# A change to a kernel

A Trainium2 kernel in raw Bass. Each change is traced through the code before it is run; then its result is given, and at the end why.

## The inputs

From the reference program:

~~~python
D_MODEL = 1024
BATCH = 1
SEQ = 256
DEPTH = 1
CHUNK = 64
Q_BLOCK = 128
EPS = 1e-6
DIFF_HEADS = 8
DIFF_DH = 64
DIFF_W = DIFF_HEADS * 2 * DIFF_DH
CH_HEADS = 8
CH_DH = 64
CH_W = CH_HEADS * CH_DH
CH_LEFT = 8
REL_CLIP = 128
PEER_HEADS = 8
PEER_NKEYS = 128
PEER_NEXP = PEER_NKEYS * PEER_NKEYS
PEER_DKEY = 128
PEER_TOPK = 16
PEER_BLOCK = 128
IN_SIZES = (DIFF_W, DIFF_W, DIFF_W, CH_W, CH_W, CH_W, D_MODEL, D_MODEL)
IN_COLS = sum(IN_SIZES)
IN_SPLITS = tuple(int(s) for s in np.cumsum(IN_SIZES)[:-1])
D_MIX = D_MODEL
D_LRU = D_MIX // 2
LRU_BLOCKS = 8
LRU_BLOCK = D_LRU // LRU_BLOCKS
CONV_WIDTH = 4
LRU_C = 8.0
N_HEADS = 8
N_KV_HEADS = 2
GQA_GROUP = N_HEADS // N_KV_HEADS
HEAD_DIM = (D_MIX - D_LRU) // N_HEADS
D_ATTN = N_HEADS * HEAD_DIM
WINDOW = 128
BLOCK_Q = 128
D_FF = 2816
RMS_EPS = 1e-6
D_IN = 2 * D_LRU + (N_HEADS + 2 * N_KV_HEADS) * HEAD_DIM
MASK_VALUE = -1e30
_drawn_inputs = setup_inputs
def setup_inputs(seed=0):
    out = dict(first_inputs(seed))
    for name, value in second_inputs(seed + 1).items():
        if name != "x":
            out[name + "_2"] = value
    return out
def setup_inputs(seed=0):
    import zlib
    import numpy as np
    out = dict(_drawn_inputs(seed))
    spreads = {}
    factors = {'b_gate': 8.0,
     'diff_lk1': 2.829,
     'diff_lq2': 2.92,
     'diff_subln_w': 4.194,
     'chunk_rel_bias': 5.658,
     'norm2_w': 8.0,
     'peer_wq': 2.976,
     'peer_keys': 2.977,
     'peer_u': 3.327,
     'peer_v': 2.956,
     'conv_b_2': 3.366,
     'b_rg_2': 42.749,
     'b_ig_2': 22.072,
     'sinks_2': 2.871,
     'ffn2_post_g_2': 3.737}
    for name, (base, spread) in spreads.items():
        noise = np.random.default_rng([zlib.crc32(name.encode()), seed]).standard_normal(out[name].shape)
        drawn = base * np.exp(spread * noise) if base else spread * noise
        out[name] = __import__('jax').numpy.asarray(drawn.astype(out[name].dtype))
    for name, factor in factors.items():
        out[name] = (out[name] * factor).astype(out[name].dtype)
    return out
~~~

## The kernel

This version passes the check below. Parts that the changes do not touch are left out, as marked.

~~~python
import numpy as np
import concourse.bass as bass
import concourse.mybir as mybir
from contextlib import ExitStack
F32 = mybir.dt.float32
F32R = mybir.dt.float32r
BF16 = mybir.dt.bfloat16
I32 = mybir.dt.int32
U32 = mybir.dt.uint32
ALU = mybir.AluOpType
ACT = mybir.ActivationFunctionType
AX = mybir.AxisListType
P = 128
T = 256
TT = T // P
D = 1024
KD = D // P
EPS = 1e-6
HEADS = 8
SUB = 64
PEER_H, NKEY, TOPK = 8, 128, 16
# ... lines 22 to 29 left out
RING = 4
AHEAD = RING - 1
_sizes = [("qk", 12), ("vd", 4), ("vc", 2), ("gate", 8), ("bd", 4), ("bc", 2), ("out", 4),
          ("wq", 4), ("pu", 64), ("pv", 64), ("gu1", 22), ("dn1", 11), ("in2", 7), ("wo", 4),
          ("gu2", 22), ("dn2", 11)]
CH = {}
NCH = 0
for _name, _n in _sizes:
    CH[_name] = NCH
# ... lines 39 to 41 left out
           ("in2", 7), ("gu2", 22)]
UN = {}
_n0 = 0
# ... lines 45 to 50 stand in the diff
GROUPS = T // GT
NORMS = ["norm1_w", "norm2_w", "final_norm_w", "ffn1_pre_g_2", "ffn1_post_g_2", "mix_pre_g_2",
         "g_attn", "mix_post_g_2", "ffn2_pre_g_2", "ffn2_post_g_2"]
def build_program(nc, A, out):
    ctx = ExitStack()
    with ctx:
        def sem(name):
            return ctx.enter_context(nc.semaphore(name))
        def sb(name, shape, dt=F32, at=ctx):
            return at.enter_context(nc.sbuf_tensor(name, shape, dt))
# ... lines 61 to 63 left out
        resid = sb("resid", [P, TT, D])
        xh = sb("xh", [P, KD, T], F32R)
        xl = sb("xl", [P, KD, T], F32R)
        wb = sb("wb", [P, 2, D])
# ... lines 68 to 78 left out
        ssq = sb("ssq", [P, TT])
        var = sb("var", [P, TT])
        nw_i = sb("nw_i", [P, TT], I32)
        nw_a = sb("nw_a", [P, TT])
        nw_b = sb("nw_b", [P, TT])
        rstd = sb("rstd", [P, TT])
        st = ExitStack()
        y = sb("y", [P, TT, D], at=st)
        junk = sb("junk", [P, D], at=st)
# ... lines 88 to 148 left out
        y_again = sb("y_again", [P, TT, D], at=st)
        junk_again = sb("junk_again", [P, D], at=st)
# ... lines 151 to 173 left out
        o2 = sb("o2", [P, TT, 4, P], at=st1)
# ... lines 175 to 189 left out
        hidden = nc.dram_tensor("hidden", (NKEY // 2, P, 2 * T), F32, kind="Internal").ap()
        acc = ctx.enter_context(nc.psum_tensor("acc", [P, 4, 512], F32))
        ub = ctx.enter_context(nc.psum_tensor("ub", [P, 2, 512], F32))
        mb = ctx.enter_context(nc.psum_tensor("mb", [P, 2, 512], F32))
# ... lines 194 to 196 left out
        c_done = sem("c_done")
        u_free = sem("u_free")
        c_read = sem("c_read")
        t_in = sem("t_in")
        t_ps = sem("t_ps")
        t_high = sem("t_high")
        t_low = sem("t_low")
        wb_in = [sem(f"wb_in{k}") for k in range(2)]
# ... lines 205 to 210 stand in the diff
        rb_ok = sem("rb_ok")
        keys_in = sem("keys_in")
        keys_go = sem("keys_go")
# ... lines 214 to 238 left out
        spill = [sem(f"spill{k}") for k in range(4)]
        fetch = [sem(f"fetch{k}") for k in range(4)]
        pool_go = sem("pool_go")
# ... lines 242 to 246 left out
        hd_g = sem("hd_g")
        hd_m = sem("hd_m")
        a_h = sem("a_h")
        a_l = sem("a_l")
# ... lines 251 to 262 left out
        la_e = sem("la_e")
        m2_ok = sem("m2_ok")
        mu_ok = sem("mu_ok")
# ... lines 266 to 272 stand in the diff
            return range(2 * j, 2 * j + 2)
        block = ctx.enter_context(nc.Block())
# ... lines 275 to 280 stand in the diff
                sp.wait_ge(w_low, c - RAW + 1)
                sp.dma_start(raw[:, slot, :],
                             stream[bass.ds(c, 1)].rearrange("a p n -> p (a n)")).then_inc(raw_in[slot], 16)
            pairs = (NCH - RAW) // 2
            with sp.Fori(0, pairs) as i:
                for j in range(2):
# ... lines 287 to 298 stand in the diff
                a = A[NORMS[n]]
                w = a.shape[1]
                pool.dma_start(wb[:, n % 2, 0:w], a.to_broadcast([P, w])).then_inc(wb_in[n % 2], 16)
# ... lines 302 to 311 left out
            pool.dma_start(lq[:, :, :], A["lq"].to_broadcast([P, 4 * SUB])
                           .rearrange("p (a b) -> p a b", a=4)).then_inc(par1, 16)
            pool.dma_start(subw[:, :], A["subln"].to_broadcast([P, P])).then_inc(par1, 16)
            pool.dma_start(bgate[:, :], A["b_gate"]).then_inc(par1, 16)
            pool.dma_start(rb[:, :, :], A["rel"]).then_inc(rb_in, 16)
# ... lines 317 to 328 left out
            pool.dma_start(keysT[:, :, :], A["keys"]).then_inc(keys_in, 16)
            pool.tensor_copy(iota8[:, :, :], iota[:, :, None].to_broadcast([P, NKEY, GT])
                             ).then_inc(iota_ok, 1)
# ... lines 332 to 358 stand in the diff
                n = i * 4 + (16 * q + j)
                if not (isinstance(n, int) and n + 4 >= 64):
                    load(n + 4, j)
                if isinstance(n, int):
                    if n + 2 < 64:
                        if (n + 2) % 16 == 0:
                            pool.wait_ge(g_sb, GROUPS * ((n + 2) // 16 + 1))
                        mp = (n + 2) % 32
                        gated(n + 2, (j + 2) % 4, slice(2 * mp, 2 * mp + 2))
# ... lines 368 to 374 stand in the diff
                    value_step(q, 3, j)
            for n in range(3, 6):
# ... lines 377 to 382 left out
            pool.dma_start(cols[:, :, :], A["cols"]).then_inc(par2, 16)
            pool.dma_start(sinkb[:, :, :], A["sinks"].to_broadcast([P, 8])
                           .rearrange("p (a b) -> p a b", a=4)).then_inc(par2, 16)
            pool.wait_ge(pool_c, 2 + 2)
            for g, name in enumerate(("w_rg", "w_ig")):
                for r in range(2):
                    pool.dma_start(bd[SUB * r:SUB * r + SUB, g, :, SUB * r:SUB * r + SUB],
                                   A[name][r]).then_inc(par2, 16)
# ... lines 391 to 398 left out
        def _(act):
            def split(c, slot):
                act.wait_ge(raw_in[slot % RAW], arrived(c, slot))
                if not isinstance(c, int) or c >= RING:
                    act.wait_ge(c_done, c - RING + 1)
                act.copy(wh[:, slot, :], raw[:, slot % RAW, :]).then_inc(w_high, 1)
            def arrived(c, slot):
                return ((c - slot % RAW) // RAW) * 16 + 16 if isinstance(c, int) else \
                    (c - slot % RAW) * (16 // RAW) + 16
            def ahead(c):
                if isinstance(c, int) and c + AHEAD < NCH:
                    split(c + AHEAD, (c + AHEAD) % RING)
            def ahead_at(c, cmod):
                split(c + AHEAD, (cmod + AHEAD) % RING)
            nt = [0]
            def transposed(dh, dl, tiles, to=0):
                for g in range(tiles // 2):
                    act.wait_ge(t_ps, nt[0] + 1)
                    act.copy(dh[:, to + 2 * g:to + 2 * g + 2, :],
                             acc[:, g, :].rearrange("p (a b) -> p a b", a=2)).then_inc(t_high, 1)
                    nt[0] += 1
            def read_acc(dst, stage, banks=4):
                act.wait_ge(c_done, CH[stage] + dict(_sizes)[stage])
                for b in range(banks):
# ... lines 423 to 431 stand in the diff
                act.copy(qkT[:, 2 * j:2 * j + 2, :],
                         ub[:, j % 2, :].rearrange("p (a b) -> p a b", a=2)).then_inc(u_free, 1)
            with act.Fori(1, 3) as i:
                for j in range(4):
                    ahead_at(i * 4 + j, j)
                    act.wait_ge(c_done, i * 4 + (j + 1))
                    act.copy(qkT[:, bass.ds(i * 8 + 2 * j, 2), :],
# ... lines 439 to 441 left out
            read_acc(vd, "vd")
            for c in range(CH["vc"], CH["vc"] + 2):
                ahead(c)
            read_acc(vc, "vc", banks=2)
            act.wait_ge(par1, 48)
            with act.Fori(0, 2) as i:
                for j in range(4):
                    ahead_at(i * 4 + (CH["gate"] + j), CH["gate"] + j)
                    act.wait_ge(c_done, i * 4 + (CH["gate"] + j + 1))
                    for k in range(2):
                        last = act.activation(gate[:, bass.ds(i * 8 + (2 * j + k), 1), :],
                                              ub[:, j % 2, k * T:k * T + T].rearrange("p (a b) -> p a b", a=1),
                                              ACT.Sigmoid, bias=bgate[:, bass.ds(i * 8 + (2 * j + k), 1)])
# ... lines 455 to 457 left out
            def attention(count, n0, sb_, pb_, pt_, mx_, r_, rr_, blocks_of, out_of, sink=False):
                def exps(n):
# ... lines 460 to 462 left out
                    for r in range(2):
                        act.activation(pb_[:, b, r, 0:nk], sb_[:, b, r, 0:nk], ACT.Exp,
                                       bias=mx_[:, b, r:r + 1], scale=-1.0,
                                       accum_out=r_[:, b, r:r + 1]).then_inc(at_ex, 1)
# ... lines 467 to 478 left out
                def output(n):
                    act.wait_ge(at_o, n0 + n + 1)
                    parts, dst = out_of(n)
                    w = P // parts
                    for r in range(parts):
                        last = act.activation(dst[:, r * w:r * w + w], mb[:, n % 2, r * w:r * w + w],
                                              ACT.Copy, scale=rr_[:, n % 4, r:r + 1])
# ... lines 486 to 497 left out
                      (2, oc[:, n % 2, (n - 16) // 2, :]))
            transposed(odh, odl, KD)
# ... lines 500 to 506 stand in the diff
                act.wait_ge(c_done, CH["wq"] + u + 1)
                act.copy(pqT[:, 2 * u:2 * u + 2, :],
                         ub[:, (UN["wq"] + u) % 2, :].rearrange("p (a b) -> p a b", a=2)).then_inc(u_free, 1)
            for n in range(4):
                tt, k = n // 2, n % 2
                act.wait_ge(sk_ps, n + 1)
                for s in range(2):
                    last = act.copy(sc12[:, tt, 4 * k:4 * k + 4, s, :],
                                    acc[:, 2 * k + s, :].rearrange("p (a b) -> p a b", a=4))
                last.then_inc(sk_sb, 1)
            CU, CV = CH["pu"], CH["pv"]
            def hidden_step(n, nmod):
                ahead_at(n + CU, CU + nmod)
                act.wait_ge(c_done, n + (CU + 1))
                if not isinstance(n, int) or n >= 4:
                    act.wait_ge(spill[nmod % 4], (n - nmod % 4) * 4)
                act.activation(hid[:, nmod % 4, :, :].rearrange("p a b -> p (a b)"), ub[:, nmod % 2, :],
                               ACT.Gelu).then_inc(hd_g, 1)
            for n in range(TOPK_U):
                hidden_step(n, n)
                for tt in range(TT):
# ... lines 528 to 530 left out
                    if n == min(16 * tt + 17, TOPK_U - 1):
                        act.wait_ge(ix_ps, tt + 1)
                        for k, dst in enumerate((i1T, i2T)):
                            act.copy(dst[:, tt * P:tt * P + P], mb[:, tt, k * P:k * P + P])
# ... lines 535 to 539 left out
            for q in range(2):
                with act.Fori(0, 4) as i:
                    for j in range(4):
                        hidden_step(i * 4 + (TOPK_U + 16 * q + j), j)
                        for g in range(2):
                            spread(i * 8 + (GROUPS * q + 2 * j + g), g,
                                   bass.ds(i * (8 * GT) + (2 * j + g) * GT, GT), q)
            def high_step(n, nmod):
                act.wait_ge(hd_m, n + 1)
                if not isinstance(n, int) or n >= 2:
                    act.wait_ge(c_done, n + (CV - 1))
                act.copy(ah[:, nmod % 2, :, :], hid[:, nmod % 4, :, :]).then_inc(a_h, 1)
            high_step(0, 0)
            def value_step(q, i, j):
                n = i * 4 + (16 * q + j)
                if not (isinstance(n, int) and n == 63):
                    high_step(n + 1, j + 1)
                ahead_at(n + CV, CV + j)
                if q in (1, 2):
                    for g in groups_at(i, j):
                        spread(i * 8 + (GROUPS * (q + 1) + g), g % 2,
                               bass.ds(i * (8 * GT) + g * GT, GT), (q + 1) % 2)
            for q in range(QG):
                if q in (1, 2):
                    act.wait_ge(hd_m, 16 * q)
                with act.Fori(0, 3) as i:
                    for j in range(4):
# ... lines 567 to 574 stand in the diff
                    ahead_at(c, cmod)
                    act.wait_ge(c_done, c + 1)
                    if not isinstance(n, int) or n >= 2:
                        act.wait_ge(f_f, n - 1)
                    act.activation(fs[:, b, :], ub[:, umod % 2, 0:T], ACT.Silu).then_inc(f_s, 1)
                for j in range(2):
                    hidden(C + j, C + j, U + j, U + j, nf + j, j % 2)
                with act.Fori(0, 5) as i:
                    for j in range(2, 6):
# ... lines 584 to 591 stand in the diff
                ahead(CH["in2"] + u)
                act.wait_ge(c_done, CH["in2"] + u + 1)
                b = (UN["in2"] + u) % 2
                src = ub[:, b, :].rearrange("p (a b) -> p a b", a=2)
                if u < 2:
                    act.copy(xin[:, 2 * u:2 * u + 2, CONV - 1:], src).then_inc(u_free, 1)
                elif u < 4:
                    act.activation(gl[:, 2 * u - 4:2 * u - 2, :], src, ACT.Gelu_apprx_tanh).then_inc(u_free, 1)
                elif u < 6:
                    act.copy(q2T[:, 2 * u - 8:2 * u - 6, :], src).then_inc(u_free, 1)
                else:
                    act.copy(q2T[:, 4, :], src[:, 0, :]).then_inc(u_free, 1)
# ... lines 604 to 608 left out
            for t in range(LT):
                act.wait_ge(rg_ps, t + 1)
                act.activation(gr[:, t, :], acc[:, t, 0:T], ACT.Sigmoid, bias=cols[:, 5, t:t + 1])
                act.activation(gi[:, t, :], acc[:, t, T:2 * T], ACT.Sigmoid, bias=cols[:, 6, t:t + 1]
# ... lines 613 to 618 left out
                      lambda n: (2, o2[:, n % 2, n // 2, :]), sink=True)
            act.wait_ge(m2_ok, 1)
            act.activation(th[:, :, :], th[:, :, :], ACT.Sqrt, scale=-1.0).then_inc(mu_ok, 1)
# ... lines 622 to 628 stand in the diff
            steps = [0]
            def link(ins):
                steps[0] += 1
                ins.then_inc(dve, 1)
                v.wait_ge(dve, steps[0])
            def low(c, slot):
                v.wait_ge(w_high, c + 1)
                v.tensor_tensor(wl[:, slot, :], raw[:, slot % RAW, :], wh[:, slot, :].bitcast(F32),
                                ALU.subtract).then_inc(w_low, 1)
            def ahead(c):
                if c + AHEAD < NCH:
                    low(c + AHEAD, (c + AHEAD) % RING)
            def ahead_at(c, cmod):
                low(c + AHEAD, (cmod + AHEAD) % RING)
            def rsqrt(dst, src, ti, ta, tb):
                link(v.tensor_scalar(ti, src.bitcast(I32), 1, None, ALU.logical_shift_right))
                link(v.tensor_scalar(dst.bitcast(I32), ti, -1.0, float(0x5F3759DF), ALU.mult, ALU.add))
                for _ in range(3):
                    link(v.tensor_tensor(ta, dst, dst, ALU.mult))
                    link(v.scalar_tensor_tensor(tb, ta, -0.5, src, ALU.mult, ALU.mult))
                    link(v.scalar_tensor_tensor(dst, tb, 1.5, dst, ALU.add, ALU.mult))
            nwb = [0]
            def rms(src, dst, scratch, factor=1.0, width=D):
                for tt in range(TT):
                    ins = v.tensor_tensor_reduce(scratch, src[:, tt, :], src[:, tt, :], 1.0, 0.0,
                                                 ALU.mult, ALU.add, ssq[:, tt:tt + 1])
                    link(ins)
                link(v.tensor_scalar(var[:, :], ssq[:, :], 1.0 / width, EPS, ALU.mult, ALU.add))
                rsqrt(rstd[:, :], var[:, :], nw_i[:, :], nw_a[:, :], nw_b[:, :])
                if factor != 1.0:
                    link(v.tensor_scalar(rstd[:, :], rstd[:, :], factor, None, ALU.mult))
                n = nwb[0]
                nwb[0] += 1
                v.wait_ge(wb_in[n % 2], 16 * (n // 2 + 1))
                for tt in range(TT):
                    last = v.scalar_tensor_tensor(dst[:, tt, :], src[:, tt, :], rstd[:, tt:tt + 1],
                                                  wb[:, n % 2, 0:width], ALU.mult, ALU.mult)
                    if tt == 0:
                        link(last)
                last.then_inc(wb_used, 1)
# ... lines 669 to 675 stand in the diff
                    v.tensor_tensor(dl[:, to + 2 * g:to + 2 * g + 2, :],
                                    acc[:, g, :].rearrange("p (a b) -> p a b", a=2),
# ... lines 678 to 688 stand in the diff
            v.memset(nd[0:SUB, T - SUB:T], MASKED).then_inc(nd_ok, 1)
            v.wait_ge(par1, 48)
            for k in range(2):
                link(v.tensor_tensor_reduce(lqj[:, :], lq[:, 2 * k, :], lq[:, 2 * k + 1, :], 1.0, 0.0,
# ... lines 693 to 698 stand in the diff
            for c in range(CH["vd"], CH["gate"]):
                ahead(c)
            with v.Fori(0, 2) as i:
# ... lines 702 to 705 left out
            link(v.tensor_scalar(lams[:, 5:6], lams[:, 4:5], -LAM_INIT, None, ALU.add))
            v.wait_ge(rb_ok, 1)
            def biased(n, n0, dst, bias_of, mx_, start_of):
                b, nk = n % 2, P * (1 + n % 2)
                v.wait_ge(at_sc, n0 + n + 1)
                for r in range(2):
                    last = v.tensor_tensor_reduce(dst[:, b, r, 0:nk], acc[:, 2 * b + r, 0:nk],
                                                  bias_of(n, r)[:, T - nk:T], -0.125, start_of(n, r),
                                                  ALU.add, ALU.min, mx_[:, b, r:r + 1])
# ... lines 715 to 720 left out
            def first_weights(n):
# ... lines 722 to 725 left out
                if n < 16:
# ... lines 727 to 729 left out
                    v.scalar_tensor_tensor(p_sb[:, b, 0, 0:nk], p_sb[:, b, 1, 0:nk], rc[:, b:b + 1],
                                           p_sb[:, b, 0, 0:nk], ALU.mult, ALU.add).then_inc(at_a, 1)
# ... lines 732 to 739 left out
            for tt in range(TT):
                for h in range(HEADS):
                    o = y[:, tt, h * P:h * P + P]
                    link(v.tensor_tensor_reduce(junk[:, 0:P], o, o, 1.0, 0.0, ALU.mult, ALU.add,
                                                sso[:, tt * 8 + h:tt * 8 + h + 1]))
            link(v.tensor_scalar(so[1][:, :], sso[:, :], 1.0 / P, EPS, ALU.mult, ALU.add))
            rsqrt(so[2][:, :], so[1][:, :], so[0][:, :], so[3][:, :], so[4][:, :])
            link(v.tensor_scalar(so[2][:, :], so[2][:, :], 1.0 - LAM_INIT, None, ALU.mult))
            for tt in range(TT):
# ... lines 749 to 752 left out
            go_transpose()
            go_transpose()
# ... lines 755 to 758 left out
            for u in range(4):
                ahead(CH["bd"] + u)
                n = UN["bd"] + u
                v.wait_ge(c_done, CH["bd"] + u + 1)
                v.tensor_tensor(mg[:, 2 * u:2 * u + 2, :], ub[:, n % 2, :].rearrange("p (a b) -> p a b", a=2),
                                gate[:, 2 * u:2 * u + 2, :], ALU.mult).then_inc(u_free, 1)
            for u in range(4):
# ... lines 766 to 768 left out
                v.wait_ge(c_done, CH["bc"] + u // 2 + 1)
# ... lines 770 to 774 left out
                link(v.tensor_tensor(m, m, gslice, ALU.add))
                link(v.tensor_copy(xh[:, 2 * u:2 * u + 2, :], m))
                v.tensor_tensor(xl[:, 2 * u:2 * u + 2, :], m, xh[:, 2 * u:2 * u + 2, :].bitcast(F32),
                                ALU.subtract).then_inc(bt_done, 1)
            v.wait_ge(bt_done, 4)
# ... lines 780 to 794 stand in the diff
            lowest = -3.0e38
            CU, CV = CH["pu"], CH["pv"]
# ... lines 797 to 808 left out
            for tt in range(TT):
                v.wait_ge(sk_sb, 2 * tt + 2)
                units = [(h, s) for h in range(PEER_H) for s in range(2)]
                def each(items, ops):
                    for k, it in enumerate(items):
                        ins = ops(*it)
                        if k == len(items) - 1:
                            link(ins)
# ... lines 817 to 824 left out
                link(v.tensor_tensor(cand[:, :, :].rearrange("p h (a b) -> p h a b", a=TOPK),
                                     v16[:, :, 0, :, None].to_broadcast(sq),
                                     v16[:, :, 1, None, :].to_broadcast(sq), ALU.add))
# ... lines 828 to 877 left out
            def gates_step(q, i, j):
                for g in range(2):
                    onehots(i * 8 + (GROUPS * q + 2 * j + g), g,
                            bass.ds(i * (8 * GT) + (2 * j + g) * GT, GT), q)
# ... lines 882 to 884 left out
            for q in range(2):
                with v.Fori(1 - q, 4) as i:
                    for j in range(4):
                        gates_step(q, i, j)
            def lowpart(n, k):
                v.wait_ge(a_h, n + 1)
                v.tensor_tensor(al[:, k % 2, :, :], hid[:, k % 4, :, :], ah[:, k % 2, :, :].bitcast(F32),
                                ALU.subtract).then_inc(a_l, 1)
            lowpart(0, 0)
            def value_step(q, i, j):
                n = i * 4 + (16 * q + j)
                if not (isinstance(n, int) and n == 63):
                    lowpart(n + 1, j + 1)
                if q in (1, 2):
                    for g in groups_at(i, j):
                        onehots(i * 8 + (GROUPS * (q + 1) + g), g % 2,
                                bass.ds(i * (8 * GT) + g * GT, GT), q + 1)
                ahead_at(n + CV, CV + j)
            for q in range(QG):
                with v.Fori(0, 3) as i:
                    for j in range(4):
# ... lines 906 to 916 stand in the diff
                    ahead_at(c, cmod)
                    v.wait_ge(f_s, n + 1)
                    if not isinstance(n, int) or n >= 2:
# ... lines 920 to 923 left out
                    v.tensor_copy(fh[:, dst, :], ff[:, b:b + 1, :]).then_inc(u_free, 1)
                    v.wait_ge(u_free, 2 + U - nf + n + 1)
                    v.tensor_tensor(fl[:, dst, :], ff[:, b:b + 1, :], fh[:, dst, :].bitcast(F32),
                                    ALU.subtract).then_inc(f_l, 1)
                for j in range(2):
                    hidden(C + j, C + j, U + j, nf + j, j % 2, slice(j, j + 1))
                with v.Fori(0, 5) as i:
                    for j in range(2, 6):
                        hidden(i * 4 + (C + j), C + j, U + j, i * 4 + (nf + j), j % 2,
# ... lines 933 to 947 stand in the diff
            v.wait_ge(par2, 96)
            lamc = cols[:, 7, :]
# ... lines 950 to 952 left out
            v.tensor_scalar(lsg[:, 2, :], lsg[:, 1, :], 1.0, None, ALU.add).then_inc(ls_z, 1)
            v.wait_ge(ls_e, 2)
            v.wait_ge(ls_z, 2)
            link(v.tensor_scalar(lsg[:, 2, :], lsg[:, 2, :], -1.0, None, ALU.add))
            link(v.tensor_scalar(lsg[:, 5, :], lsg[:, 2, :], 0.0, None, ALU.is_equal))
            link(v.tensor_tensor(lsg[:, 2, :], lsg[:, 2, :], lsg[:, 5, :], ALU.add))
            link(v.tensor_tensor(lsg[:, 3, :], lsg[:, 3, :], lsg[:, 5, :], ALU.add))
# ... lines 960 to 963 left out
            link(v.tensor_tensor(lsg[:, 3, :], lsg[:, 3, :], lsg[:, 4, :], ALU.add))
            link(v.tensor_scalar(lsg[:, 3, :], lsg[:, 3, :], -8.0, None, ALU.mult))
            v.wait_ge(u_free, 2 + UN["in2"] + 2)
            for t in range(LT):
                link(v.tensor_scalar(xc[:, t, :], xin[:, t, 0:T], cols[:, 0, t:t + 1], cols[:, 4, t:t + 1],
                                     ALU.mult, ALU.add))
                for w in range(1, CONV):
                    ins = v.scalar_tensor_tensor(xc[:, t, :], xin[:, t, w:w + T], cols[:, w, t:t + 1],
                                                 xc[:, t, :], ALU.mult, ALU.add)
                    if w < CONV - 1:
                        link(ins)
                ins.then_inc(xc_ok, 1)
            for t in range(LT):
                v.wait_ge(rg_sb, t + 1)
                ins = v.tensor_scalar(la[:, t, :], gr[:, t, :], lsg[:, 3, t:t + 1], None, ALU.mult)
            ins.then_inc(la_ok, 1)
# ... lines 980 to 983 left out
            v.scalar_tensor_tensor(th[:, :, :], gr[:, :, :], 1.0, th[:, :, :], ALU.add, ALU.mult
# ... lines 985 to 988 left out
            def win_weights(n):
# ... lines 990 to 994 left out
                link(v.tensor_tensor(rs2[:, b, :], rs2[:, b, :], es2[:, b, :], ALU.add))
# ... lines 996 to 999 left out
            for n in range(8):
                if n + 1 < 8:
                    win_bias(n + 1)
# ... lines 1003 to 1009 stand in the diff
            for t in range(LT):
                ins = v.tensor_tensor_scan(hs[:, t, :], la[:, t, :], gi[:, t, :], 0.0, ALU.mult, ALU.add)
            link(ins)
# ... lines 1013 to 1016 left out
            link(v.tensor_scalar(wv[:, :], ub[:, 0, 0:T], 1.0 / 512, EPS, ALU.mult, ALU.add))
            rsqrt(wr_[:, :], wv[:, :], wi_[:, :], wa_[:, :], wb_[:, :])
            for t in range(LT):
                ins = v.scalar_tensor_tensor(hs[:, t, :], hs[:, t, :], cols[:, 8, t:t + 1], wr_[:, :],
                                             ALU.mult, ALU.mult)
            link(ins)
            link(v.tensor_copy(xh[:, 0:LT, :], hs[:, :, :]))
            v.tensor_tensor(xl[:, 0:LT, :], hs[:, :, :], xh[:, 0:LT, :].bitcast(F32), ALU.subtract
                            ).then_inc(yl_ok, 1)
# ... lines 1026 to 1038 stand in the diff
            pe.wait_ge(consts, 3)
# ... lines 1040 to 1046 stand in the diff
                for g in range(tiles // 2):
                    for k in range(2):
                        for tt in range(TT):
                            col = (2 * g + k) * P
                            last = pe.transpose(acc[:, g, k * T + tt * P:k * T + tt * P + P],
                                                src[:, tt, col:col + P], ident[:, :])
                    last.then_inc(t_ps, 1)
                    nt[0] += 1
            def three(dst, stand, move, first, last):
                (sh, sl), (mh, ml) = stand, move
                pe.matmul(dst, sh, mh, start=first, stop=False)
                pe.matmul(dst, sh, ml, start=False, stop=False)
                return pe.matmul(dst, sl, mh, start=False, stop=last)
            def unit(slot, u, ubank, kt=KD, at=0, sh=xh, sl=xl, tiles=2):
                if u is not None:
# ... lines 1062 to 1069 left out
            def unit_chunk(c, cmod, u, umod, tiles=2):
                pe.wait_ge(w_low, c + 1)
                unit(cmod % RING, u, umod % 2, tiles=tiles).then_inc(c_done, 1)
            def acc_chunk(c, cmod, sh, sl, k0, first, last, width=2):
                pe.wait_ge(w_low, c + 1)
                slot = cmod % RING
                for k in range(4 // width):
                    for tt in range(TT):
                        for nb in range(width):
                            o = (k * width + nb) * 512
                            tok = slice(tt * P, tt * P + P)
                            ins = three(acc[:, tt * width + nb, :],
# ... lines 1082 to 1084 left out
                ins.then_inc(c_done, 1)
# ... lines 1086 to 1092 left out
            pe.wait_ge(c_read, 1)
# ... lines 1094 to 1099 left out
            def attention(count, n0, q_of, k_of, pb_, pt_, v_of, single_of):
# ... lines 1101 to 1120 left out
                def output(n):
# ... lines 1122 to 1125 left out
                    parts = 1 if single_of(n) else 2
# ... lines 1127 to 1140 left out
            pe.wait_ge(c_read, 2)
# ... lines 1142 to 1151 left out
            for u in range(4):
                pe.wait_ge(w_low, CH["bd"] + u + 1)
                n = UN["bd"] + u
                unit((CH["bd"] + u) % RING, n, n % 2, sh=odh, sl=odl).then_inc(c_done, 1)
            for c in range(CH["bc"], CH["bc"] + 2):
# ... lines 1157 to 1160 left out
                last.then_inc(c_done, 1)
# ... lines 1162 to 1182 left out
            def hidden_step(n, nmod):
                if not isinstance(n, int) or n >= 2:
                    pe.wait_ge(hd_g, n - 1)
# ... lines 1186 to 1192 left out
            def spread(n, b):
# ... lines 1194 to 1196 left out
                for k in range(GT):
                    dst = mb[:, b, k * QW:k * QW + QW]
# ... lines 1199 to 1219 left out
            def value_step(q, i, j, first=False, last=False):
                n = i * 4 + (16 * q + j)
                pe.wait_ge(a_l, n + 1)
                acc_chunk(n + CV, CV + j, ah[:, j % 2, :, :], al[:, j % 2, :, :], 0, first, last)
                if q in (1, 2):
                    for g in groups_at(i, j):
                        spread(i * 8 + (GROUPS * (q + 1) + g), g % 2)
# ... lines 1227 to 1261 left out
            last.then_inc(c_done, 1)
# ... lines 1263 to 1280 left out
            for k in range(4):
                acc_chunk(CH["wo"] + k, CH["wo"] + k, xh, xl, 2 * k, k == 0, k == 3)
            ffn("gu2", "dn2", FT)
def layout(inputs):
    n = {k: np.asarray(a) for k, a in inputs.items()}
# ... lines 1286 to 1296 left out
    s = np.split(w_in, [1024, 2048, 3072, 3584, 4096, 4608], axis=1)
    qd, kd, vd, qc, kc, vc, gates = s
    parts = {
        "qk": chunks(tiles(np.concatenate([qd, kd, qc, kc], axis=1))),
        "vd": wide(vd), "vc": wide(vc), "gate": chunks(tiles(gates)),
        "bd": chunks(tiles(n["w_branch_diff"][0])), "bc": chunks(tiles(n["w_branch_chunk"][0])),
        "out": wide(n["w_out"][0]), "wq": chunks(tiles(n["peer_wq"][0])),
    }
# ... lines 1305 to 1311 stand in the diff
        parts["dn" + name] = wide(n[f"{b}_w_down_2"][0])
    w2 = n["w_in_2"][0]
    def by_pair(a, axis):
        shape = a.shape[:axis] + (2, 4, SUB) + a.shape[axis + 1:]
        return a.reshape(shape).swapaxes(axis, axis + 1).reshape(a.shape)
    w2 = np.concatenate([w2[:, :1024], by_pair(w2[:, 1024:1536], 1), w2[:, 1536:]], axis=1)
    parts["in2"] = chunks(tiles(w2))
    wo = n["w_o_2"][0]
    parts["wo"] = wide(np.concatenate([wo[:512], by_pair(wo[512:], 0)], axis=0))
    stream = np.concatenate([np.asarray(parts[name]) for name, _ in _sizes], axis=0)
    def columns(a):
        return np.ascontiguousarray(a.reshape(-1, P).T)
    rev = np.pad(n["chunk_rel_bias"][0][:, ::-1], ((0, 0), (P - 1, P - 1)), mode="edge")
    rel = np.stack([rev[:, P - 1 - q:P - 1 - q + T] for q in range(P)])
    A = {
        "wstream": stream, "x": n["x"][0],
        "lq": np.concatenate([n["diff_lq1"], n["diff_lk1"], n["diff_lq2"], n["diff_lk2"]], axis=1),
# ... lines 1329 to 1331 left out
        "cols": np.stack([columns(n["conv_w_2"][0][k]) for k in range(CONV)]
                         + [columns(n[k][0]) for k in ("conv_b_2", "b_rg_2", "b_ig_2", "lru_lambda_2",
                                                       "g_lru_out_2")], axis=1),
# ... lines 1335 to 1338 left out
    for name in NORMS:
        if name not in A:
            A[name] = n[name].reshape(1, D)
    return {k: np.ascontiguousarray(a) for k, a in A.items()}
def kernel(**inputs):
# ... lines 1344 to 1347 left out
    A = {k: nc.dram_tensor(f"in_{k}", a.shape, mybir.dt.from_np(a.dtype), kind="ExternalInput").ap()
# ... lines 1349 to 1353 left out
~~~

## The check

Each version is built for the chip and then run in the instruction-level simulator with its race detector on. The run must end, and the outputs must be finite and agree with the reference within bounds. A version can fail by a data race, a semaphore race, a deadlock, NaN or inf, wrong values, a read of memory that it has not written, or a refusal by the build. The simulator fills memory that was never written with NaN and refuses most reads of bytes that still belong to an earlier tile.

## Change 1, to the kernel above

~~~diff
--- before.py
+++ after.py
@@ -45,6 +45,7 @@
 for _name, _n in _usizes:
     UN[_name] = _n0
     _n0 += _n
+LAST_R = 2 * 5
 QG = 4
 QW = NKEY // QG
 GT = 8
@@ -205,6 +206,10 @@
         wb_used = sem("wb_used")
         x_in = sem("x_in")
         x_out = sem("x_out")
+        r_ok = sem("r_ok")
+        sq_ok = sem("sq_ok")
+        half_ok = sem("half_ok")
+        rs_ok = sem("rs_ok")
         consts = sem("consts")
         par1 = sem("par1")
         rb_in = sem("rb_in")
@@ -266,7 +271,6 @@
         yq_ok = sem("yq_ok")
         ss_ps = sem("ss_ps")
         yl_ok = sem("yl_ok")
-        done = sem("done")
         def groups_at(i, j):
             if isinstance(i, int):
                 return range(4 * j, 4 * j + 4) if j < 2 else ()
@@ -275,6 +279,7 @@
         @block.sync
         def _(sp):
             stream = A["wstream"]
+            sp.dma_start(resid[:, :, :], A["x"].rearrange("(a p) d -> p a d", p=P)).then_inc(x_in, 16)
             for c in range(RAW):
                 sp.dma_start(raw[:, c, :], stream[c]).then_inc(raw_in[c % RAW], 16)
             def load(c, slot):
@@ -287,12 +292,12 @@
                     load(i * 2 + (RAW + j), j)
             for c in range(RAW + 2 * pairs, NCH):
                 load(c, c % RAW)
-            sp.wait_ge(done, 1)
-            sp.dma_start(out.rearrange("(a p) d -> p a d", p=P), resid[:, :, :]).then_inc(x_out, 16)
-            sp.wait_ge(x_out, 16)
+            for tt in range(TT):
+                sp.wait_ge(r_ok, LAST_R + tt + 1)
+                sp.dma_start(out[tt * P:tt * P + P, :], resid[:, tt, :]).then_inc(x_out, 16)
+            sp.wait_ge(x_out, 32)
         @block.gpsimd
         def _(pool):
-            pool.dma_start(resid[:, :, :], A["x"].rearrange("(a p) d -> p a d", p=P)).then_inc(x_in, 16)
             def load_wb(n):
                 if n >= 2:
                     pool.wait_ge(wb_used, n - 1)
@@ -332,27 +337,26 @@
             def store(n, k):
                 pool.wait_ge(hd_g, n + 1)
                 pool.sem_inc(pool_go, 1)
-                pool.dma_start(hidden[bass.ds(n, 1)].rearrange("a p n -> p (a n)"),
+                pool.dma_start(hidden[bass.ds(n + 4, 1)].rearrange("a p n -> p (a n)"),
                                hid[:, k, :, :].rearrange("p a b -> p (a b)")).then_inc(spill[k], 16)
-            def load(n, k, first=False):
-                if first:
-                    pool.wait_ge(spill[k], 16 * 16)
-                else:
-                    pool.wait_ge(a_l, n - 3)
-                    pool.sem_inc(pool_go, 1)
+            def load(n, k):
+                pool.wait_ge(a_l, n - 3)
+                pool.sem_inc(pool_go, 1)
                 pool.dma_start(hid[:, k, :, :].rearrange("p a b -> p (a b)"),
                                hidden[bass.ds(n, 1)].rearrange("a p n -> p (a n)")).then_inc(fetch[k], 16)
-            with pool.Fori(0, 16) as i:
+            with pool.Fori(0, 15) as i:
                 for k in range(4):
                     store(i * 4 + k, k)
-            for k in range(4):
-                load(k, k, first=True)
             def gated(n, k, mp):
-                pool.wait_ge(fetch[k], (n - k) * 4 + 16)
-                pool.sem_inc(pool_go, 1)
+                if not isinstance(n, int) or n >= 4:
+                    pool.wait_ge(fetch[k], (n - k) * 4)
+                    pool.sem_inc(pool_go, 1)
                 pool.tensor_tensor(hid[:, k, :, :], hid[:, k, :, :], G[:, mp, :], ALU.mult
                                    ).then_inc(hd_m, 1)
+            for k in range(4):
+                pool.wait_ge(spill[k], 15 * 16)
             pool.wait_ge(g_sb, GROUPS)
+            pool.wait_ge(hd_g, 64)
             gated(0, 0, slice(0, 2))
             gated(1, 1, slice(2, 4))
             def value_step(q, i, j):
@@ -368,7 +372,10 @@
                 else:
                     gated(n + 2, (j + 2) % 4, bass.ds(i * 8 + (2 * (16 * (q % 2) + j + 2)), 2))
             for q in range(QG):
-                with pool.Fori(0, 3) as i:
+                if q == 0:
+                    for j in range(4):
+                        value_step(0, 0, j)
+                with pool.Fori(1 if q == 0 else 0, 3) as i:
                     for j in range(4):
                         value_step(q, i, j)
                 for j in range(4):
@@ -423,9 +430,36 @@
                     tt, nb = (b // 2, b % 2) if banks == 4 else (b, 0)
                     last = act.copy(dst[:, tt, nb * 512:nb * 512 + 512], acc[:, b, :])
                 last.then_inc(c_read, 1)
-            for c in range(AHEAD):
+            nsq, nr, nrs = [0], [0], [0]
+            halves = [0]
+            def squares(src_of, scratch, ready=True, nh=None):
+                for tt in range(TT):
+                    if ready:
+                        nr[0] += 1
+                        act.wait_ge(r_ok, nr[0])
+                    if not ready and tt == 1 and nh is not None:
+                        nh[0] += 1
+                        act.wait_ge(half_ok, nh[0])
+                    if nsq[0]:
+                        act.wait_ge(sq_ok, nsq[0])
+                    act.activation(scratch[:, :], src_of(tt), ACT.Square, accum_out=ssq[:, tt:tt + 1]
+                                   ).then_inc(sq_ok, 1)
+                    nsq[0] += 1
+            def resid_of(tt):
+                return resid[:, tt, :]
+            def acc_of(tt):
+                return acc[:, 2 * tt:2 * tt + 2, :].rearrange("p a b -> p (a b)")
+            def scaled(dst):
+                nrs[0] += 1
+                act.wait_ge(rs_ok, nrs[0])
+                act.activation(dst[:, 1, :], dst[:, 1, :], ACT.Copy, scale=rstd[:, 1:2]).then_inc(t_in, 1)
+            act.wait_ge(x_in, 16)
+            squares(resid_of, junk, ready=False)
+            for c in range(AHEAD - 1):
                 split(c, c)
+            scaled(y)
             transposed(xh, xl, KD)
+            split(AHEAD - 1, AHEAD - 1)
             for j in range(4):
                 ahead(j)
                 act.wait_ge(c_done, j + 1)
@@ -500,7 +534,8 @@
             transposed(och, ocl, 4)
             for c in range(CH["bd"], CH["bd"] + 6 + 4):
                 ahead(c)
-            read_acc(y, "out")
+            squares(resid_of, junk)
+            scaled(y)
             transposed(xh, xl, KD)
             for u in range(4):
                 ahead(CH["wq"] + u)
@@ -567,8 +602,10 @@
                         value_step(q, i, j)
                 for j in range(4):
                     value_step(q, 3, j)
-            read_acc(y_again, "pv")
+            squares(resid_of, junk_again)
             def ffn(gu, dn, nf):
+                squares(resid_of, junk_again)
+                scaled(y_again)
                 transposed(xh, xl, KD)
                 C, U = CH[gu], UN[gu]
                 def hidden(c, cmod, u, umod, n, b):
@@ -584,8 +621,11 @@
                         hidden(i * 4 + (C + j), C + j, i * 4 + (U + j), U + j, i * 4 + (nf + j), j % 2)
                 for c in range(CH[dn], CH[dn] + 11):
                     ahead(c)
-                read_acc(y_again, dn)
+                act.wait_ge(c_done, CH[dn] + 11)
+                squares(acc_of, junk_again, ready=False, nh=halves)
             ffn("gu1", "dn1", 0)
+            squares(resid_of, junk_again)
+            scaled(y_again)
             transposed(xh, xl, KD)
             act.wait_ge(x2_sb, 3)
             for u in range(7):
@@ -622,7 +662,8 @@
             transposed(xh, xl, 4, to=4)
             for c in range(CH["wo"], CH["wo"] + 4):
                 ahead(c)
-            read_acc(y_again, "wo")
+            act.wait_ge(c_done, CH["wo"] + 4)
+            squares(acc_of, junk_again, ready=False, nh=halves)
             ffn("gu2", "dn2", 22)
         @block.vector
         def _(v):
@@ -669,7 +710,46 @@
                 v.wait_ge(wb_used, n + 1)
             nt = [0]
             def go_transpose():
-                v.engine_nop().then_inc(t_in, 1)
+                v.engine_nop().then_inc(t_in, 2)
+            nsq = [0]
+            def weighted(src_of, dst, banks=False):
+                n = nwb[0]
+                nwb[0] += 1
+                v.wait_ge(wb_in[n % 2], 16 * (n // 2 + 1))
+                if banks:
+                    v.tensor_tensor(dst[:, 1, :], src_of(1), wb[:, n % 2, :], ALU.mult).then_inc(half_ok, 1)
+                    v.wait_ge(sq_ok, nsq[0] + 1)
+                    last = v.tensor_tensor(dst[:, 0, :], src_of(0), wb[:, n % 2, :], ALU.mult)
+                else:
+                    for tt in range(TT):
+                        last = v.tensor_tensor(dst[:, tt, :], src_of(tt), wb[:, n % 2, :], ALU.mult)
+                last.then_inc(wb_used, 1)
+                nsq[0] += 2
+                v.wait_ge(sq_ok, nsq[0])
+                link(v.tensor_scalar(var[:, :], ssq[:, :], 1.0 / D, EPS, ALU.mult, ALU.add))
+                rsqrt(rstd[:, :], var[:, :], nw_i[:, :], nw_a[:, :], nw_b[:, :])
+                v.wait_ge(wb_used, n + 1)
+            def resid_of(tt):
+                return resid[:, tt, :]
+            def acc_of(tt):
+                return acc[:, 2 * tt:2 * tt + 2, :].rearrange("p a b -> p (a b)")
+            def norm(dst):
+                weighted(resid_of, dst)
+                v.engine_nop().then_inc(rs_ok, 1)
+                v.tensor_scalar(dst[:, 0, :], dst[:, 0, :], rstd[:, 0:1], None, ALU.mult).then_inc(t_in, 1)
+            nr = [0]
+            def next_resid(ins):
+                nr[0] += 1
+                ins.then_inc(r_ok, 1)
+            def add_norm(stage, scratch, factor=1.0):
+                v.wait_ge(c_done, CH[stage] + dict(_sizes)[stage])
+                weighted(acc_of, scratch, banks=True)
+                if factor != 1.0:
+                    link(v.tensor_scalar(rstd[:, :], rstd[:, :], factor, None, ALU.mult))
+                for tt in range(TT):
+                    next_resid(v.scalar_tensor_tensor(resid[:, tt, :], scratch[:, tt, :], rstd[:, tt:tt + 1],
+                                                      resid[:, tt, :], ALU.mult, ALU.add))
+                v.wait_ge(r_ok, nr[0])
             def transposed(dh, dl, tiles, to=0):
                 for g in range(tiles // 2):
                     v.wait_ge(t_high, nt[0] + 1)
@@ -678,11 +758,10 @@
                                     dh[:, to + 2 * g:to + 2 * g + 2, :].bitcast(F32),
                                     ALU.subtract).then_inc(t_low, 1)
                     nt[0] += 1
-            for c in range(AHEAD):
+            v.wait_ge(x_in, 16)
+            norm(y)
+            for c in range(AHEAD - 1):
                 low(c, c)
-            v.wait_ge(x_in, 16)
-            rms(resid, y, junk[:, :])
-            go_transpose()
             v.wait_ge(consts, 3)
             link(v.scalar_tensor_tensor(nd[:, :], ndi[:, :], -1.0, ndi[:, :], ALU.mult, ALU.min))
             link(v.tensor_scalar(nd[:, :], nd[:, :], 8.0, None, ALU.mult))
@@ -693,6 +772,7 @@
                                             ALU.mult, ALU.add, lams[:, k:k + 1]))
             v.engine_nop().then_inc(lam_s, 2)
             transposed(xh, xl, KD)
+            low(AHEAD - 1, AHEAD - 1)
             with v.Fori(0, 3) as i:
                 for j in range(4):
                     ahead_at(i * 4 + j, j)
@@ -780,15 +860,13 @@
             v.engine_nop().then_inc(keys_go, 1)
             for c in range(CH["out"], CH["out"] + 4):
                 ahead(c)
-            ncd = [2]
-            def add_acc(src):
-                ncd[0] += 1
-                v.wait_ge(c_read, ncd[0])
+            def add_acc(stage):
+                v.wait_ge(c_done, CH[stage] + dict(_sizes)[stage])
                 for tt in range(TT):
-                    link(v.tensor_tensor(resid[:, tt, :], resid[:, tt, :], src[:, tt, :], ALU.add))
-            add_acc(y)
-            rms(resid, y, junk[:, :])
-            go_transpose()
+                    next_resid(v.tensor_tensor(resid[:, tt, :], resid[:, tt, :], acc_of(tt), ALU.add))
+                v.wait_ge(r_ok, nr[0])
+            add_acc("out")
+            norm(y)
             transposed(xh, xl, KD)
             for u in range(4):
                 ahead(CH["wq"] + u)
@@ -906,11 +984,14 @@
                         value_step(q, i, j)
                 for j in range(4):
                     value_step(q, 3, j)
-            add_acc(y_again)
-            rms(resid, resid, junk_again[:, :])
+            add_acc("pv")
+            weighted(resid_of, y_again)
+            for tt in range(TT):
+                next_resid(v.tensor_scalar(resid[:, tt, :], y_again[:, tt, :], rstd[:, tt:tt + 1], None,
+                                           ALU.mult))
+            v.wait_ge(r_ok, nr[0])
             def ffn(gu, dn, nf):
-                rms(resid, y_again, junk_again[:, :])
-                go_transpose()
+                norm(y_again)
                 transposed(xh, xl, KD)
                 C, U = CH[gu], UN[gu]
                 def hidden(c, cmod, umod, n, b, dst):
@@ -933,15 +1014,10 @@
                                bass.ds(i * 4 + j, 1))
                 for c in range(CH[dn], CH[dn] + 11):
                     ahead(c)
-                ncd[0] += 1
-                v.wait_ge(c_read, ncd[0])
-                rms(y_again, y_again, junk_again[:, :], factor=0.5)
-                for tt in range(TT):
-                    link(v.tensor_tensor(resid[:, tt, :], resid[:, tt, :], y_again[:, tt, :], ALU.add))
+                add_norm(dn, y_again, factor=0.5)
             ffn("gu1", "dn1", 0)
             v.engine_nop().then_inc(par2_go, 1)
-            rms(resid, y_again, junk_again[:, :])
-            go_transpose()
+            norm(y_again)
             transposed(xh, xl, KD)
             for u in range(7):
                 ahead(CH["in2"] + u)
@@ -1003,7 +1079,7 @@
                 win_weights(n)
             v.wait_ge(at_d, 32)
             o2f = o2[:, :, :, :].rearrange("p a b c -> p a (b c)")
-            rms(o2f, o2f, junk_again[:, 0:512], width=512)
+            rms(o2f, o2f, y_again[:, 0, 0:512], width=512)
             go_transpose()
             v.wait_ge(mu_ok, 1)
             link(v.tensor_tensor(gi[:, :, :], gi[:, :, :], th[:, :, :], ALU.mult))
@@ -1026,13 +1102,8 @@
             transposed(xh, xl, 4, to=4)
             for c in range(CH["wo"], CH["wo"] + 4):
                 ahead(c)
-            ncd[0] += 1
-            v.wait_ge(c_read, ncd[0])
-            rms(y_again, y_again, junk_again[:, :])
-            for tt in range(TT):
-                link(v.tensor_tensor(resid[:, tt, :], resid[:, tt, :], y_again[:, tt, :], ALU.add))
+            add_norm("wo", y_again)
             ffn("gu2", "dn2", 22)
-            v.engine_nop().then_inc(done, 1)
         @block.tensor
         def _(pe):
             pe.sem_inc(u_free, 2)
@@ -1040,7 +1111,7 @@
             nt = [0]
             nin = [0]
             def transpose(src, tiles):
-                nin[0] += 1
+                nin[0] += 2
                 pe.wait_ge(t_in, nin[0])
                 if nt[0]:
                     pe.wait_ge(t_low, nt[0])
@@ -1305,7 +1376,7 @@
     u = n["peer_u"][0].reshape(NKEY, NKEY, KD, P).transpose(1, 3, 2, 0)
     u = u.reshape(NKEY // 2, 2, P, D).transpose(0, 2, 1, 3).reshape(NKEY // 2, P, CW)
     w = n["peer_v"][0].reshape(NKEY, NKEY // 2, 2 * D).transpose(1, 0, 2)
-    parts["pu"], parts["pv"] = u, w
+    parts["pu"], parts["pv"] = np.concatenate([u[4:], u[:4]], axis=0), w
     for name, b in (("1", "ffn1"), ("2", "ffn2")):
         gu = tiles(n[f"{b}_w_gu_2"][0]).reshape(2, FT, P, D).transpose(1, 2, 0, 3).reshape(FT, P, CW)
         parts["gu" + name] = gu
~~~

### Trace

1. The diff in order.
   - `LAST_R = 10`. New semaphores `r_ok`, `sq_ok`, `half_ok`, `rs_ok`; `done` goes.
   - The x load moves from the Pool queue to the sync queue. The output leaves as two DMAs, and `x_out` is waited at 32.
   - Pool: `store` writes `hidden[n + 4]`, 15 trips. `load` loses `first`. `gated` skips the fetch wait for n<4, and value step i=0 of q=0 is unrolled.
   - ACT: `squares` (into `junk`/`junk_again`, `ssq`) and `scaled` (`y[:,1]`, `t_in`). Some `read_acc` calls go. Split 2 moves after the first transposes.
   - DVE: `weighted`, `norm`, `add_norm`; `add_acc` reads `acc`; `go_transpose` adds 2; the o2 scratch moves to `y_again`.
   - PE: `nin` steps by 2.
   - Layout: `pu` is rotated by 4 chunks.

2. Does `r_ok` reach the waits in step? DVE adds 2 in each of: out, pv, final norm, dn1, wo, dn2, so the pairs end at 2, 4, 6, 8, 10, 12. ACT calls with `ready=True` are: out (1,2), pv (3,4), ffn1 entry (5,6), in2 (7,8), ffn2 entry (9,10). Sync waits 11 and 12. Each ACT wait names exactly the residual version wanted.

3. `sq_ok`: ACT makes nine `squares` calls, 18 increments: x, out, pv, ffn1, dn1, in2, wo, ffn2, dn2. DVE calls `weighted` in the order norm, norm, final, ffn1 norm, dn1, in2, wo, ffn2 norm, dn2, also nine. The g_attn `rms` sits between the sixth and the seventh, so the shared `nwb` gives it n=6, which is `g_attn` in `NORMS`. `wb_used` still rises once per use.

4. Can ACT overwrite `ssq` or DVE overwrite `resid` too soon? DVE reads `ssq` after both squares and links the result. The next ACT squares needs either a later `r_ok` or a `c_done` that depends on later DVE work. The final norm rewrites `resid` only after `v.wait_ge(sq_ok, nsq[0])`, when ACT has finished reading it. The WAW on the scratch is closed by ACT's own `sq_ok` wait.

5. PSUM: do ACT and DVE meet in a bank in `add_norm`? At dn1 ACT squares banks 0,1 while DVE multiplies `src_of(1)`, banks 2,3, and raises `half_ok`. ACT's tt=1 waits `half_ok` 1. DVE's tt=0 waits `sq_ok, nsq[0] + 1`, which is ACT's tt=0 done. Then the two swap. The Trainium skill's PSUM page makes any two engines in one bank and quadrant a collision, reads included; the two waits keep them apart. `half_ok` takes values 1, 2, 3 for dn1, wo, dn2, and ACT's `halves` matches. Each DVE op has one PSUM input, the allowed number.

6. Who now stops PE from overwriting `acc`, with `c_read` no longer raised at out, pv, dn and wo? The next PE writers to `acc` are the transposes, behind `t_in`. DVE's `t_in` comes after its `acc` reads, and those follow ACT's squares through `sq_ok`. The visible PE waits on `c_read` are 1 and 2, still raised by `vd` and `vc`. Other PE lines are left out, so any later wait there is not visible.

7. `t_in` has two producers. First norm: DVE +1, ACT +1, PE waits 2. The two `go_transpose` calls give 4 and 6; the out norm gives 8. Could DVE's +2 stand in for a missing ACT +1? After each `norm`, DVE runs `transposed`, which waits `t_high`, which needs `t_ps`, which needs PE past that wait. So each sum holds exactly its own increments.

8. `scaled` reads `rstd` and `y[:,1]`. `weighted` ends with the linked rsqrt and `wait_ge(wb_used, n + 1)`, then the nop raises `rs_ok`. The tt=0 product, not linked itself, is followed by tt=1 on the same engine; the skill's ScalarE/VectorE queues are strict FIFO and the wait is on the later one. There are five norms and five `scaled` calls. The next `rstd` write comes after the transposes, hence after ACT's scaling.

9. Does startup stall? ACT: x_in, squares, split 0, split 1, scaled, transposes, split 2. DVE: x_in, norm (needs only ACT squares and `wb_in`), low 0, low 1, nd and lambda work, transposes, low 2. Splits 0 and 1 need no DVE result beyond the raw loads; `rs_ok` precedes low 0. PE transposes need `t_in` 2, both supplied. Split 2 needs raw slot space freed by the lows already issued. `split` and `low` keep index order, so `w_high` and `w_low` count as before.

10. Hidden rotation. `pu` chunk n now holds pair n+4 for n<60, and chunks 60..63 hold pairs 0..3. Store n=0 writes `hidden[4]`; n=59 writes `hidden[63]`, inside the 64 rows. Steps 60..63 leave pairs 0..3 in slots 0..3; ACT's wait at n=60 is `spill[0]` ≥ 240, exactly 15 stores. Rows 0..3 of `hidden` are never written: are they read? `load` gets n+4, so 4..63 only.

11. Fetch counts. gated(0..3) use resident slots, after `spill` 240 on all four and `hd_g` 64. gated(4,0) waits 16, the first fetch; gated(63,3) waits 60*4 = 240, the fifteenth. Middle: n=30, k=2 waits 112, the seventh fetch of slot 2 (6,10,...,30). `load(4)` waits `a_l` 1, when slot 0 has been read by both ACT and DVE. The unrolled trip n=0..3 gives gated 2..5 with `mp` 2..5, and the loop resumes at i=1 with gated 6. Does the Pool wait on `hd_g` 64 block ACT? ACT's hidden loop needs only spills, already issued, and no `hd_m`.

12. Scratch and buffers. `y_again` at the o2 `rms` was last read by the in2 transposes, finished before DVE passed `t_high`. `junk` at out was last touched by DVE before `r_ok` 1. At pv, `junk_again` is written only after c_done of pv, later than the pool and PE uses. At out, `y` is rewritten after the branch transposes completed. Stack overlaps are in left-out lines, but the same buffers were live there before.

13. Output: tt=0 leaves after `r_ok` 11 while DVE writes only tt=1. The two DMAs share `x_out`, yet the sole wait is the full 32, the case the skill's DMA page allows.

14. Weighing: values agree algebraically (norm product reordered, 0.5 kept in `rstd`), and counts close. The riskiest new access is the paired ACT/DVE reading of `acc` in `add_norm`, closed by `act.wait_ge(half_ok, nh[0])` and `v.wait_ge(sq_ok, nsq[0] + 1)`. A pass is forecast, with residual doubt over left-out PE waits and buffer stacks.

Verdict before the run: it passes the check (chance of passing: 84 in 100).

### Result

The version passed the check.

## Why change 1 passed

A near version produced NaN or inf:

~~~text
NonfiniteError: hidden has 65536 nan elements, 100%
~~~

From that version to this one (the hunks that bear on the fault; 7 others are left out):

~~~diff
--- before.py
+++ after.py
@@ -337,5 +338,5 @@
                 pool.wait_ge(hd_g, n + 1)
                 pool.sem_inc(pool_go, 1)
-                pool.dma_start(hidden[bass.ds(n, 1)].rearrange("a p n -> p (a n)"),
+                pool.dma_start(hidden[bass.ds(n + 4, 1)].rearrange("a p n -> p (a n)"),
                                hid[:, k, :, :].rearrange("p a b -> p (a b)")).then_inc(spill[k], 16)
             def load(n, k):
~~~

The place most easily broken is the row number of a spilled hidden pair. The layout, `np.concatenate([u[4:], u[:4]], axis=0)`, makes step n compute pair n+4 for n below 60, and steps 60 to 63 compute pairs 0 to 3, which stay in the four `hid` slots. The value phase fetches by pair number: `load(n + 4, j)` reads `hidden` rows 4 to 63. The store must therefore write by pair, and `hidden[bass.ds(n + 4, 1)]` writes rows 4 to 63 in its 15 times 4 steps.

The near version stores to `hidden[bass.ds(n, 1)]`, so it writes rows 0 to 59. Rows 60 to 63 are never written, and memory never written holds NaN. One row is 128 by 512, or 65536 elements, the count in the message, all NaN. The message does not name the row; likely it is row 60, the first unwritten one fetched.

By the code, fetches 4 to 59 would also return the hidden values of the pair four higher: finite but wrong (not run to an output). The deciding rule comes from the code, rows written against rows read, and from the check's NaN fill.

On a chip. No chip run of this version is shown, and a pass in the simulator leaves that open.

The trace in hindsight. The forecast was right. Step 10 decided it: stores cover rows 4 to 63, loads ask only for 4 to 63, and the resident pairs 0 to 3 need no row. Step 11's counts hold too: 16 for pair 4, 112 for pair 30, 240 for pair 63. No step's conclusion is false, but step 6 misstates one order: in `add_norm` DVE reads banks 2,3 before ACT squares them, and it is the later `v.wait_ge(sq_ok, nsq[0])` in `weighted` that puts DVE's next `t_in` after ACT's squares. Step 14 rated the bank pairing in `add_norm` riskiest; the near run stopped at `hidden` and says nothing of that pairing. Step 6 left PE waits in unprinted lines open, and step 12 left the stack overlaps open, leaning on earlier liveness; the pass settles both for the simulator only. Step 8 leans on queue order for the unlinked first product.

To carry over. When a change rotates the order in which blocks are produced and keeps some resident, list the spill rows written and the rows fetched under the same block number, including the last few rows.
